# A change to a kernel

A Trainium2 kernel in raw Bass. Each change is traced through the code before it is run; then its result is given, and at the end why.

## The inputs

From the reference program:

~~~python
D_MODEL = 1024
BATCH = 1
SEQ = 512
DEPTH = 2
CHUNK = 64
N_B_LAYERS = DEPTH // 2
N_A_LAYERS = DEPTH - N_B_LAYERS
SSM_EXPAND = 2
SSM_D_INNER = SSM_EXPAND * D_MODEL
SSM_HEAD_DIM = 64
SSM_HEADS = SSM_D_INNER // SSM_HEAD_DIM
SSM_GROUPS = 8
SSM_HEADS_PER_GROUP = SSM_HEADS // SSM_GROUPS
SSM_STATE = 128
SSM_CONV = 4
SSM_CONV_DIM = SSM_D_INNER + 2 * SSM_GROUPS * SSM_STATE
SSM_IN_DIM = 2 * SSM_D_INNER + 2 * SSM_GROUPS * SSM_STATE + SSM_HEADS
SSD_CHUNK = CHUNK
DT_MIN = 0.001
DT_MAX = 0.1
DIFF_HEAD_DIM = 64
DIFF_V_DIM = 2 * DIFF_HEAD_DIM
DIFF_HEADS = D_MODEL // DIFF_V_DIM
DIFF_WIDTH = DIFF_HEADS * DIFF_V_DIM
KV_DIM = DIFF_HEADS * 2 * DIFF_HEAD_DIM + DIFF_WIDTH
Q_BLOCK = 128
ALIBI_MAX_EXP = 8.0
EPS = 1e-5
DEPTH_2 = 1
N_META = 16
D_MIX = D_MODEL
D_POOL = D_MIX // 4
POOL_WINDOWS = (2, 4, 8, 16)
POOL_GROUPS = len(POOL_WINDOWS)
POOL_GW = D_POOL // POOL_GROUPS
D_CONV = D_MIX // 4
CONV_K = 31
D_RNN = D_MIX - D_POOL - D_CONV
RG_HEADS = 8
def setup_inputs(seed=0):
    out = dict(first_inputs(seed))
    for name, value in second_inputs(seed + 1).items():
        if name != "x":
            out[name + "_2"] = value
    return out
def setup_inputs(seed=0):
    import zlib
    import numpy as np
    out = dict(_drawn_inputs(seed))
    spreads = {}
    factors = {'a_conv_b': 4.003,
     'kv_norm_g': 2.69,
     'b_norm_g': 2.713,
     'b_sub_g': 3.797,
     'convb_dw_b_2': 5.932,
     'convb_ln_g_2': 3.73,
     'convb_ln_b_2': 8.0,
     'rg_b_a_2': 62.382,
     'rg_b_x_2': 36.152}
    for name, (base, spread) in spreads.items():
        noise = np.random.default_rng([zlib.crc32(name.encode()), seed]).standard_normal(out[name].shape)
        drawn = base * np.exp(spread * noise) if base else spread * noise
        out[name] = __import__('jax').numpy.asarray(drawn.astype(out[name].dtype))
    for name, factor in factors.items():
        out[name] = (out[name] * factor).astype(out[name].dtype)
    return out
~~~

## The kernel

This version passes the check below. Parts that the changes do not touch are left out, as marked.

~~~python
import math
from contextlib import ExitStack
import concourse.bass as bass
from concourse import mybir
ALU = mybir.AluOpType
ACT = mybir.ActivationFunctionType
AX = mybir.AxisListType
F32 = mybir.dt.float32
F32R = mybir.dt.float32r
P = 128
D = 1024
KT = D // P
SEQ = 512
META = 16
T2 = SEQ + META
HALF2 = T2 // 2
NT = SEQ // P
GROUPS = 8
HPG = 4
DINNER = 2048
CONV_DIM = 4096
# ... lines 22 to 24 left out
DW_K = 31
POOL_PAD = 16
U_DT = 0
U_MAMBA = 1
U_WOUT = U_MAMBA + 6 * GROUPS
U_ATT = U_WOUT + 16
U_BOUT = U_ATT + 4 * HEADS
U_IN2 = U_BOUT + 8
# ... lines 33 to 36 left out
M_MAMBA = 1
# ... lines 38 to 43 left out
C_GROUP = 0
GW = 24
C_ANORM = C_GROUP + GW * GROUPS
C_KVN = C_ANORM + 8
C_BN = C_KVN + 8
C_FIN = C_BN + 8
# ... lines 50 to 57 stand in the diff
C_LNG = C_DWB + 2
C_LNB = C_LNG + 2
C_RGW = C_LNB + 2
# ... lines 61 to 65 left out
K_ID = 0
# ... lines 67 to 71 left out
class Lin:
    def __init__(self, c, k=0, reg=None):
        self.c, self.k, self.reg = c, k, reg
    def __add__(self, n):
        return Lin(self.c + n, self.k, self.reg)
    def __sub__(self, n):
        return self + (-n)
    def __mul__(self, n):
        return Lin(self.c * n, self.k * n, self.reg)
    @property
    def half(self):
        assert self.k % 2 == 0
        return Lin(self.c // 2, self.k // 2, self.reg)
    @property
    def par(self):
        assert self.k % 2 == 0
        return self.c % 2
    @property
    def v(self):
        return self.c if self.reg is None or self.k == 0 else self.reg * self.k + self.c
class Steps:
# ... lines 93 to 101 left out
    def mark(self, ins):
        self(ins)
        self.wait()
# ... lines 105 to 114 left out
def build(nc, t):
    with ExitStack() as ctx:
        def sb(name, shape, dt=F32):
            return ctx.enter_context(nc.sbuf_tensor(name, shape, dt))
# ... lines 119 to 121 left out
        a_hi = sb("a_hi", [P, KT, T2], F32R)
        a_lo = sb("a_lo", [P, KT, T2], F32R)
# ... lines 124 to 126 left out
        rt = sb("rt", [P, T2])
        par = sb("par", [P, NPAR])
# ... lines 129 to 137 left out
        bnag = sb("bnag", [P, NT, 2])
        cst = sb("cst", [P, 3])
        stat = sb("stat", [P, 96])
        psum = ctx.enter_context(nc.psum_tensor("psum", [P, 8, 512], F32))
# ... lines 142 to 145 left out
        def place(*shape, at=None):
            at = top[0] if at is None else at
            n = math.prod(shape)
            top[0] = at + n
            assert top[0] <= ARENA, top[0]
            v = arena[:, at:at + n]
            if len(shape) == 2:
                v = v.rearrange("p (a b) -> p a b", a=shape[0])
            if len(shape) == 3:
                v = v.rearrange("p (a b c) -> p a b c", a=shape[0], b=shape[1])
            return v
        one, eps1, eps2 = cst[:, 0:1], cst[:, 1:2], cst[:, 2:3]
        ident = con[:, K_ID:K_ID + P]
        causal = con[:, K_CAUSAL:K_CAUSAL + P]
        decay_in = place(HPG, NT, P, at=0)
        MIX = top[0]
# ... lines 162 to 174 left out
        gun = place(2, SEQ)
        tok = place(3, NT, 32)
        gsq = place(2, SEQ, at=MIX)
# ... lines 178 to 184 stand in the diff
        ssq2 = place(T2)
        asc = place(2 * P * 10, at=0)
        awt = place(10, P)
        aq = place(2, SEQ, at=KT * T2)
# ... lines 189 to 216 left out
        ft = place(SEQ, at=6 * T2)
        fs = place(SEQ)
        osb = place(NT, D)
        gout = place(D)
        S = {}
        for name in (
# ... lines 223 to 230 stand in the diff
            "sq_ready ss_ready nst_ready ah_ready al_ready nsd_ready nrs_ready nrb_ready nrt_ready bh_ready bl_ready "
            "sc_ready scs_ready mx_ready ex_ready w_ready wt_tp wt_ready vt_tp vt_ready sg_ready o_ready osd_ready "
            "on_ready ont_ready og_ready oh_ready ol_ready "
# ... lines 234 to 241 left out
        def bank(i):
            return psum[:, i, :]
# ... lines 244 to 251 left out
        def stat_at(c, n=NT, rows=P):
            return stat[0:rows, c:c + n]
        X_SUM, X_SD, X_RS = 0, 4, 8
# ... lines 255 to 261 left out
        def _(sp):
            def load(u, w, k0, col):
                if u.reg is not None or u.c >= 2:
# ... lines 265 to 280 stand in the diff
                group(Lin(3, 2, i))
            for k in range(2):
                for m in range(4):
                    load(Lin(U_WOUT + 4 * k + m), t["a_w_out"], k * KT, Lin(m * P))
            with sp.Fori(0, 2) as i:
# ... lines 286 to 295 left out
            for half in range(2):
                for p in range(4):
                    u = Lin(U_BOUT + 4 * half + p)
                    sp.wait_ge(S["lo_ready"], u.c - 1)
# ... lines 300 to 302 left out
            for n, c in enumerate(IN2_TILES):
                if n >= 12:
                    sp.wait_ge(S["unit_done"], U_IN2 + n - 1)
# ... lines 306 to 326 left out
            for n in range(16):
                u = Lin(U_LAST + n)
                sp.wait_ge(S["lo_ready"], u.c - 1)
# ... lines 330 to 332 left out
            for i in range(NT):
                for f, ready in ((0, "left_done"), (1, "out_done")):
                    sp.wait_ge(S[ready], i + 1)
                    sp.dma_start(t["out"][P * i:P * i + P, SEQ * f:SEQ * f + SEQ],
                                 osb[:, i, SEQ * f:SEQ * f + SEQ]).then_inc(S[f"out{f}"], 16)
            for f in range(2):
                sp.wait_ge(S[f"out{f}"], 16 * NT)
        @block.gpsimd
        def _(pool):
            pool.dma_start(par[:, C_ANORM:C_KVN], t["params"][:, C_ANORM:C_KVN]).then_inc(S["anorm_in"], 16)
# ... lines 343 to 349 stand in the diff
            pool.wait_ge(S["acs_out"], 16)
            pool.wait_ge(S["xsum_ready"], NT)
            pool.wait_ge(S["x_tp"], KT)
            def spread(g):
                pool.dma_start(decay_in.rearrange("p h c l -> p (h c l)"),
                               t["acs"][ds((g * HPG).v, HPG), :].rearrange("h l -> (h l)").partition_broadcast(P)
                               ).then_inc(S["ab_in"], 16)
            def exponents(s):
# ... lines 358 to 361 left out
                nc.gpsimd.tensor_tensor(mix, decay_in, gacs.rearrange("p (c h) -> p h c", h=HPG).unsqueeze(3)
                                        .to_broadcast([P, HPG, NT, P]), ALU.subtract).then_inc(S["seg_ready"], 1)
# ... lines 364 to 368 left out
            pool.wait_ge(S["tok_ready"], 1)
# ... lines 370 to 388 left out
        def _(pe):
            mm, tp = nc.tensor.matmul, nc.tensor.transpose
            def tile_of(u, m, xh, xl, wide, k0=0, first=True, last=True, ks=range(KT), ready=None,
                        begin=None, end=None, lo="lo_ready"):
                begin = ks[0] == 0 if begin is None else begin
                end = ks[-1] == KT - 1 if end is None else end
                if first and begin and (m.reg is not None or m.c >= 2):
                    pe.wait_ge(S["acc_read"], (m - 1).v)
                pe.wait_ge(S[lo], 1 if lo == "half_lo" else (u + 1).v)
                if wide:
                    outs = [(psum[:, 2 * m.par + a, 0:HALF2], HALF2 * a, HALF2) for a in range(2)]
                else:
                    outs = [(acc(m), 0, SEQ)]
                for i, k in enumerate(ks):
                    if ready is not None:
                        pe.wait_ge(S[ready[0]], ready[1] + i)
                    for n, (wv, xv) in enumerate(((w_hi, xh), (w_hi, xl), (w_lo, xh))):
                        for out, c0, cn in outs:
                            ins = mm(out, wv[:, u.par, k, :], xv[:, k0 + k, c0:c0 + cn],
                                     start=(first and begin and i == 0 and n == 0),
                                     stop=(last and end and i == len(ks) - 1 and n == 2), skip_group_check=True)
                if end:
                    ins.then_inc(S["unit_done"], 1)
            def sums(out, v, tiles, ready):
                for i, (c0, cn) in enumerate(tiles):
                    ins = mm(out[0:cn, i:i + 1], v[:, c0:c0 + cn], one, start=True, stop=True,
                             skip_group_check=True)
                ins.then_inc(ready, 1)
            def spread(out, col, tiles, ready):
                for i, (c0, cn) in enumerate(tiles):
                    ins = tp(out[:, c0:c0 + cn], col[0:cn, i:i + 1].to_broadcast([cn, P]), ident[0:cn, 0:cn])
                ins.then_inc(ready, 1)
# ... lines 421 to 429 stand in the diff
                    if k % 2 == 0:
                        pe.wait_ge(S[f"x_in{k // 2}"], 16)
                    if k >= 6:
                        pe.wait_ge(S["x_lo"], k - 5)
                        pe.wait_ge(S["x_cpv" if k == 6 else "x_cpa"], 1)
# ... lines 435 to 459 stand in the diff
                    pe.wait_ge(S["u_ready"], s.v)
                for c in range(NT):
                    for j in range(2):
                        ins = tp(bank(4 + c // 2)[:, 256 * (c % 2) + P * j:256 * (c % 2) + P * j + P],
                                 sx[:, 2 + j, P * c:P * c + P], ident)
# ... lines 465 to 499 left out
            def group(g):
                u, m, s = g * 6 + U_MAMBA, g * 6 + M_MAMBA, g - 1
                tile_of(u, m, a_hi, a_lo, False)
                ssd_turn(s)
                tile_of(u + 1, m + 1, a_hi, a_lo, False)
                ssd_states(s)
                tile_of(u + 2, m + 2, a_hi, a_lo, False)
                ssd_y(s)
                tile_of(u + 3, m + 3, a_hi, a_lo, False)
                tile_of(u + 4, m + 4, a_hi, a_lo, False)
                group_sums(s)
                tile_of(u + 5, m + 5, a_hi, a_lo, False, ks=range(6))
                group_spread(s)
                tile_of(u + 5, m + 5, a_hi, a_lo, False, ks=range(6, KT))
            def first_group(j):
                tile_of(Lin(U_MAMBA + j), Lin(M_MAMBA + j), a_hi, a_lo, False)
            def turn_steps(v, at, ready=None):
                for c in range(NT):
                    ins = tp(bank(6)[:, at + 32 * c:at + 32 * c + 32], v[96:128, P * c:P * c + P],
# ... lines 519 to 528 stand in the diff
            pe.wait_ge(S["x_cpa"], 4)
            pe.wait_ge(S["tab_in"], 16)
            for c in range(NT):
                ins = mm(bank(7)[96:128, P * c:P * c + P], tok[:, 1, c, :], causal, start=True, stop=True,
                         skip_group_check=True)
            ins.then_inc(S["dt_cum"], 1)
            first_group(4)
            first_group(5)
            pe.wait_ge(S["dt_endexp"], 1)
            turn_steps(dts[6], 0)
            turn_steps(dts[7], P, "dt_tp")
# ... lines 540 to 548 left out
            def wout_first(j, k, ks=range(KT)):
                u = Lin(U_WOUT + 4 * k + j)
                pe.wait_ge(S["lo_ready"], (u + 1).v)
                for n in ks:
                    for i, (wv, xv) in enumerate(((w_hi, b_hi), (w_hi, b_lo), (w_lo, b_hi))):
                        ins = mm(bank((1, 0, 2, 3)[j]), wv[:, u.par, n, :], xv[:, k * KT + n, 0:SEQ],
                                 start=(k == 0 and n == 0 and i == 0), stop=(k == 1 and n == KT - 1 and i == 2),
                                 skip_group_check=True)
# ... lines 557 to 613 left out
            def head(n, attend=True, finish=True):
                u, m, s, f = n * 4 + U_ATT, n * 4 + M_ATT, n - 1, n - 2
                first = n.reg is None and n.c == 0
                def proj(j, ks=range(KT)):
                    tile_of(u + j, m + j, *((a_hi, a_lo) if j < 2 else (b_hi, b_lo)), False, ks=ks,
                            ready={0: ("al_ready", 1), 2: ("bl_ready", 1)}.get(j) if first else None)
# ... lines 620 to 713 left out
            for k in range(KT):
                ins = mm(bank(5)[0:META, 0:1], sqm[:, k, :], one, start=(k == 0), stop=(k == KT - 1),
                         skip_group_check=True)
# ... lines 717 to 722 left out
            def in2_gate(n, ks=range(KT)):
                u, m = Lin(U_IN2 + n), Lin(M_IN2 + n)
                if ks[0] == 0:
                    pe.wait_ge(S["acc_read"], (m - 1).v)
                    pe.wait_ge(S["hi_ready"], (u + 1).v)
                for k in ks:
                    ins = mm(bank(2 * m.par), w_raw[:, u.par, k, :], h[:, k, META:T2],
                             start=(k == 0), stop=(k == KT - 1), skip_group_check=True)
                if ks[-1] == KT - 1:
                    ins.then_inc(S["unit_done"], 1)
# ... lines 733 to 765 left out
            in2_gate(12)
            pe.wait_ge(S["dw_ready"], 2)
            pe.wait_ge(S["acc_read"], M_IN2 + 10)
            for i, (c0, cn) in enumerate(TOKENS1):
                for j in range(2):
# ... lines 771 to 784 stand in the diff
                    ins = mm(bank(6 + j), pwt[:, k, j, :], dwo[:, k, 0:SEQ],
                             start=(k == 0), stop=(k == 1), skip_group_check=True)
            ins.then_inc(S["pwm_ready"], 1)
# ... lines 788 to 795 left out
            pe.wait_ge(S["acc_read"], m.c - 1)
            pe.wait_ge(S["hi_ready"], u.c + 1)
# ... lines 798 to 804 left out
            ins.then_inc(S["unit_done"], 1)
# ... lines 806 to 869 left out
        def _(act):
            own = Steps(act, S["act_own"])
            ac = nc.scalar.activation
            def hi(u):
                act.wait_ge(S[f"raw{u.par}"], (u.half * 16 + 16).v)
                if u.reg is not None or u.c >= 2:
                    act.wait_ge(S["unit_done"], (u - 1).v)
                ac(w_hi[:, u.par, :, :], w_raw[:, u.par, :, :], ACT.Copy).then_inc(S["hi_ready"], 1)
            def whole(u):
                act.wait_ge(S[f"raw{u.par}"], (u.half * 16 + 16).v)
                for k in range(KT):
                    ins = ac(w_raw[:, u.par, k, :], w_raw[:, u.par, k, :], ACT.Copy, scale=gfm[:, k:k + 1])
                ins.then_inc(S["hi_ready"], 1)
            def root(out, in_, eps, scale, ready):
                ac(out, in_, ACT.Sqrt, scale=scale, bias=eps[0:out.shape[0], :]).then_inc(ready, 1)
            def turned_high(ks):
                for k in ks:
                    act.wait_ge(S["x_tp"], k + 1)
                    ac(a_hi[:, k, 0:SEQ], bank(2 + k % 6), ACT.Copy,
                       scale=par[:, C_ANORM + k:C_ANORM + k + 1]).then_inc(S["x_hi"], 1)
            def turned_copies(ks):
                for k in ks:
                    act.wait_ge(S["x_lo"], k + 1)
                    ac(h[:, k, META:T2], bank(2 + k % 6), ACT.Copy).then_inc(S["x_cpa"], 1)
            def token_squares(i):
                ac(b_hi[:, 2 * i:2 * i + 2, 0:SEQ], x_tok[:, i, :].rearrange("p (a b) -> p a b", a=2), ACT.Square,
                   accum_out=stat[:, X_SUM + i:X_SUM + i + 1]).then_inc(S["xsum_ready"], 1)
            act.wait_ge(S["consts_set"], 5)
# ... lines 898 to 921 stand in the diff
                act.wait_ge(S["acc_read"], (g * 6 + (M_MAMBA + j + 1)).v)
                ac(conv[:, j % 2, :], pre[:, 3:3 + SEQ], ACT.Identity, scale=gconv[:, 5 * j + 3:5 * j + 4],
                   bias=gconv[:, 5 * j + 4:5 * j + 5]).then_inc(S["tap_ready"], 1)
            def silu(g, j):
# ... lines 926 to 928 left out
                else:
                    act.wait_ge(S["acc_read"], (g * 6 + (M_MAMBA + j + 1)).v)
# ... lines 931 to 942 left out
            def token_decays(s):
                for r in range(HPG):
                    rows = slice(64 * (r % 2), 64 * (r % 2) + 64)
# ... lines 946 to 958 left out
            def group(g):
                u, s = g * 6 + U_MAMBA, g - 1
                hi(u + 2)
                first_tap(g, 0)
                decays(s)
                hi(u + 3)
                first_tap(g, 1)
                token_decays(s)
                silu(g, 0)
                hi(u + 4)
                first_tap(g, 2)
                act.wait_ge(S["y_ready"], (s + 1).v)
                silu(g, 1)
                hi(u + 5)
                output_squares(s)
                first_tap(g, 3)
                silu(g, 2)
                hi(u + 6)
                silu(g, 3)
                silu(g, 4)
                group_root(s)
                output_high(s)
                hi(u + 7)
                silu(g, 5)
            g, u = Lin(0), Lin(U_MAMBA)
            hi(u + 2)
            first_tap(g, 0)
# ... lines 986 to 993 stand in the diff
            hi(u + 4)
            first_tap(g, 2)
            silu(g, 2)
            hi(u + 5)
            first_tap(g, 3)
            act.wait_ge(S["dt_acs"], 2)
            ac(dts[7][96:128, :], dts[7][96:128, :], ACT.Exp).then_inc(S["dt_endexp"], 1)
# ... lines 1001 to 1004 left out
            act.wait_ge(S["dt_tp"], 1)
            ac(tok[:, 0, :, :].rearrange("p b c -> p (b c)"), bank(6)[:, 0:P], ACT.Copy).then_inc(S["tok_ready"], 1)
# ... lines 1007 to 1013 left out
            def wout_tile(m, j, prep=True):
# ... lines 1015 to 1017 left out
                act.wait_ge(S["acc_read"], (m + (M_WOUT + 1)).v)
# ... lines 1019 to 1044 left out
            act.wait_ge(S["unit_done"], U_WOUT + 14)
# ... lines 1046 to 1048 left out
            root(stat_at(N_SD), bank(7)[:, 0:NT], eps1, 1.0 / D, S["nsd_ready"])
            act.wait_ge(S["nrb_ready"], 1)
            ac(rt[:, 0:SEQ], bank(6), ACT.Copy).then_inc(S["nrt_ready"], 1)
            b_operand(range(4, KT))
            act.wait_ge(S["lam_sum"], 1)
# ... lines 1054 to 1059 stand in the diff
                act.wait_ge(S["mx_ready"], (s * NT + (q + 1)).v)
                own.mark(ac(stat_at(A_NB + 2 * q, 2), stat_at(A_MX + 2 * q, 2), ACT.Copy, scale=-0.125))
                for i in range(2):
# ... lines 1063 to 1180 left out
            def first_tap_long(j):
                act.wait_ge(S["acc_read"], M_IN2 + 2 * j + 2)
                at = C_DWW + DW_K * j + DW_K - 1
                ac(dwo[:, j, :], cu[:, j, DW_K - 1 + META:DW_K - 1 + T2], ACT.Identity, scale=par[:, at:at + 1],
                   bias=par[:, C_DWB + j:C_DWB + j + 1]).then_inc(S["tap0_ready"], 1)
            def first_tap_short(j):
                act.wait_ge(S["acc_read"], M_IN2 + 5 + j)
                at = C_RGW + 4 * j + 3
# ... lines 1189 to 1286 left out
            for n in (10, 11):
                act.wait_ge(S["unit_done"], U_LAST + 8)
                for i in (2 * n - 20, 2 * n - 19):
                    ac(osb[:, i, SEQ:D], bank(4 + i), ACT.Square, accum_out=stat_at(O_LEFT + i, 1)).then_inc(S["left_sq"], 1)
# ... lines 1291 to 1301 left out
        def _(dve):
            own = Steps(dve, S["dve_own"])
            tt, ts, stt, cp = (nc.vector.tensor_tensor, nc.vector.tensor_scalar, nc.vector.scalar_tensor_tensor,
# ... lines 1305 to 1307 left out
            def lo(u):
                dve.wait_ge(S["hi_ready"], (u + 1).v)
                tt(w_lo[:, u.par, :, :], w_raw[:, u.par, :, :], f32(w_hi[:, u.par, :, :]), ALU.subtract
# ... lines 1311 to 1317 stand in the diff
                own.mark(tt(z, e, w, ALU.mult))
                own.mark(tt(z2, z, z, ALU.mult))
                own.mark(ts(out, z2, 1.0 / (2 * LOG1P_TERMS + 1), None, ALU.mult))
# ... lines 1321 to 1323 left out
            def log1p_end(z, mx, out):
                own.mark(stt(out, out, 1.0, z, ALU.add, ALU.mult))
                own.mark(stt(out, out, 2.0, mx, ALU.mult, ALU.add))
            nc.vector.memset(rt[:, 0:P + 256], 0.0).then_inc(S["warm_set"], 1)
            nc.vector.memset(stat[:, :], 1.0).then_inc(S["consts_set"], 1)
            nc.vector.memset(pre[:, 0:3], 0.0).then_inc(S["consts_set"], 1)
# ... lines 1330 to 1335 stand in the diff
                    dve.wait_ge(S["x_hi"], k + 1)
                    stt(a_lo[:, k, 0:SEQ], bank(2 + k % 6), par[:, C_ANORM + k:C_ANORM + k + 1],
                        f32(a_hi[:, k, 0:SEQ]), ALU.mult, ALU.subtract).then_inc(S["x_lo"], 1)
            def turned_copies(ks):
                for k in ks:
                    dve.wait_ge(S["x_tp"], k + 1)
                    cp(h[:, k, META:T2], bank(2 + k % 6)).then_inc(S["x_cpv"], 1)
# ... lines 1343 to 1370 stand in the diff
                    own(cp(gconv[:, :], par[:, ds((g * GW + C_GROUP).v, 20)]))
                dve.wait_ge(S["unit_done"], (g * 6 + (U_MAMBA + j + 1)).v)
                if j < 4:
                    if g.reg is not None or g.c + j > 0:
                        dve.wait_ge(S["pre_silu"], (g * 4 + j).v)
                    tt(pre[:, 3:3 + SEQ], acc(m), rt[:, 0:SEQ], ALU.mult).then_inc(S["acc_read"], 1)
                    return
                dve.wait_ge(S["silu_done"], (n - 1).v)
                tt(conv[:, j % 2, :], acc(m), rt[:, 0:SEQ], ALU.mult).then_inc(S["acc_read"], 1)
            def taps_of(g, j):
                c = conv[:, j % 2, :]
                w = [gconv[:, 5 * j + k:5 * j + k + 1] for k in range(3)]
                dve.wait_ge(S["tap_ready"], (g * 4 + (j + 1)).v)
                own.mark(stt(c, pre[:, 2:2 + SEQ], w[2], c, ALU.mult, ALU.add))
                own.mark(stt(c, pre[:, 1:1 + SEQ], w[1], c, ALU.mult, ALU.add))
                stt(c, pre[:, 0:SEQ], w[0], c, ALU.mult, ALU.add).then_inc(S["pre_silu"], 1)
            g, u = Lin(0), Lin(U_MAMBA)
            evacuate_in(g, 0)
            lo(u + 2)
# ... lines 1390 to 1400 stand in the diff
            log1p_terms(z2, step, range(LOG1P_TERMS - 1, 0, -1))
            own.mark(stt(step, step, 1.0, z, ALU.add, ALU.mult))
            stt(step, step, 2.0, pos, ALU.mult, ALU.add).then_inc(S["dt_tok"], 1)
# ... lines 1404 to 1406 left out
            dve.wait_ge(S["dt_cum"], 1)
            ts(d[6], bank(7)[rows, :], stat[rows, EA:EA + 1], -1.0, ALU.mult, ALU.mult).then_inc(S["dt_acs"], 1)
            dve.wait_ge(S["dt_acs"], 1)
# ... lines 1410 to 1412 left out
            ins.then_inc(S["dt_acs"], 1)
# ... lines 1414 to 1418 left out
            dve.wait_ge(S["dt_tp"], 1)
            dve.wait_ge(S["tok_ready"], 1)
            tt(tok[:, 2, :, :].rearrange("p b c -> p (b c)"), bank(6)[:, P:2 * P], step, ALU.mult
               ).then_inc(S["dt_tok"], 1)
            dve.wait_ge(S["dt_tok"], 2)
# ... lines 1424 to 1480 left out
            def group(g):
                u, s = g * 6 + U_MAMBA, g - 1
                group_columns(s)
                evacuate_in(g, 0)
                lo(u + 2)
                taps_of(g, 0)
                weigh_x(s)
                evacuate_in(g, 1)
                lo(u + 3)
                weigh_pairs(s)
                states(s)
                taps_of(g, 1)
                evacuate_in(g, 2)
                lo(u + 4)
                taps_of(g, 2)
                output(s)
                evacuate_in(g, 3)
                lo(u + 5)
                taps_of(g, 3)
                evacuate_in(g, 4)
                lo(u + 6)
                norm(s)
                normed(s)
                evacuate_in(g, 5)
                lo(u + 7)
                output_low(s)
# ... lines 1507 to 1561 left out
            def evacuate(n, j):
                dve.wait_ge(S["unit_done"], (n * 4 + (U_ATT + j + 1)).v)
                if n.reg is not None or n.c > 0:
                    if j == 1:
                        dve.wait_ge(S["vt_tp"], n.v)
                    if j == 3:
                        dve.wait_ge(S["sg_ready"], n.v)
                dst = (ak[:, n.par, :], afm, aq[:, n.par, :], agt)[j]
                tt(dst, acc(n * 4 + (M_ATT + j)), rt[:, 0:SEQ], ALU.mult).then_inc(S["acc_read"], 1)
            def biased(s, q):
                n, at = P * (q + 1), P * q * (q + 1)
# ... lines 1573 to 1580 left out
            def weigh(s, q):
                n, at = P * (q + 1), P * q * (q + 1)
# ... lines 1583 to 1714 left out
            own.mark(nc.vector.reciprocal(stat_at(N_R2, 5), stat_at(N_SD, 5)))
            tt(stat_at(N_R2), stat_at(N_R2), stat_at(N_RS), ALU.mult).then_inc(S["nrs_ready"], 1)
            own(nc.vector.memset(cu[:, :, 0:DW_K - 1], 0.0))
            own(nc.vector.memset(cxp[:, 0:3], 0.0))
# ... lines 1719 to 1726 stand in the diff
                j, k = taps.pop(0)
                src = cu[:, j, DW_K - 1 - k + META:DW_K - 1 - k + T2]
                at = C_DWW + DW_K * j + DW_K - 1 - k
                if k == 1:
                    dve.wait_ge(S["tap0_ready"], j + 1)
                else:
                    own.upto(last[j])
                ins = stt(dwo[:, j, :], src, par[:, at:at + 1], dwo[:, j, :], ALU.mult, ALU.add)
                if k == DW_K - 1:
                    ins.then_inc(S["dw_ready"], 1)
                else:
                    own(ins)
                    last[j] = own.n
            def short_conv(j):
                c = xc[:, j, :]
                for k in (2, 1, 0):
# ... lines 1743 to 1748 left out
                    at = C_RGW + 4 * j + k
# ... lines 1750 to 1811 left out
            def layer_norm_shift():
                dve.wait_ge(S["ln_sd"], 1)
                own.mark(nc.vector.reciprocal(stat_at(N_RS), stat_at(N_SD)))
                stt(stat_at(N_R2), bnag[:, :, 0], -1.0, stat_at(N_RS), ALU.mult, ALU.mult).then_inc(S["ln_shift"], 1)
            def evacuate(n):
                dve.wait_ge(S["unit_done"], U_IN2 + n + 1)
                if n in (1, 3):
                    tt(halves(cu[:, n // 2, DW_K - 1:DW_K - 1 + T2]), acc2(Lin(M_IN2 + n)), halves(bvt), ALU.mult
                       ).then_inc(S["acc_read"], 1)
                elif n < 10:
                    if n < 4:
                        dst = bgt
                    elif n < 8:
                        if n > 4:
                            dve.wait_ge(S["xc_ready"], n - 4)
                        dst = cxp[:, 3:3 + T2]
                    else:
                        dst = plp[:, n - 8, POOL_PAD:POOL_PAD + T2]
                    tt(halves(dst), acc2(Lin(M_IN2 + n)), halves(rr), ALU.mult).then_inc(S["acc_read"], 1)
                else:
                    tt(cg[:, n - 10, META:T2], bank(2 * Lin(M_IN2 + n).par), rr[:, META:T2], ALU.mult
                       ).then_inc(S["acc_read"], 1)
# ... lines 1834 to 1860 stand in the diff
            layer_norm_sums()
            one_minus_a2(2)
# ... lines 1863 to 1872 stand in the diff
            for i, k in enumerate((2, 3, 0, 1)):
                dve.wait_ge(S["yh_ready"], KT + 1 + i)
                tt(b_lo[:, k, 0:SEQ], yf[k], f32(b_hi[:, k, 0:SEQ]), ALU.subtract).then_inc(S["yl_ready"], 1)
            rnn_low(0)
            rnn_low(1)
            def out2_tile(m):
                own.mark(stt(row(h, m, META, T2), row(h, m, META, T2), par[:, ds((m + C_FIN).v, 1)],
                             rt[:, META:T2], ALU.mult, ALU.mult))
                dve.wait_ge(S["unit_done"], (m + (U_OUT2 + 1)).v)
                hm = row(h, m, META, T2)
                tt(hm, hm, acc(m + M_OUT2), ALU.add).then_inc(S["acc_read"], 1)
                if m.reg is None and m.c == 0:
                    u = Lin(U_OUT2 + 2)
                    for i, (hi, ready) in enumerate((("half_hi", "half_lo"), ("hi_ready", "lo_ready"))):
                        dve.wait_ge(S[hi], u.c + 1 if i else 1)
                        tt(w_lo[:, u.par, 4 * i:4 * i + 4, :], w_raw[:, u.par, 4 * i:4 * i + 4, :],
                           f32(w_hi[:, u.par, 4 * i:4 * i + 4, :]), ALU.subtract).then_inc(S[ready], 1)
# ... lines 1890 to 1893 left out
                stt(row(a_lo, m, 0, SEQ), row(h, m, META, T2), par[:, ds((m + C_MLP).v, 1)],
                    f32(row(a_hi, m, 0, SEQ)), ALU.mult, ALU.subtract).then_inc(S["al_ready"], 1)
# ... lines 1896 to 1956 left out
def ssd_cols(g):
    return [g * P + 2 * DINNER, g * P + (2 * DINNER + D), g * 256 + DINNER, g * 256 + (DINNER + P),
            g * 256, g * 256 + P]
# ... lines 1960 to 1968 left out
def constants():
# ... lines 1970 to 1975 left out
    for t in range(2):
        for half in range(2):
            w = windows[half, t]
            rows = slice(64 * half, 64 * half + 64)
# ... lines 1980 to 1989 left out
def kernel(**inputs):
# ... lines 1991 to 1994 left out
    par = np.zeros((P, NPAR), np.float32)
# ... lines 1996 to 2005 left out
    for at, name in ((C_ANORM, "a_norm_g"), (C_KVN, "kv_norm_g"), (C_BN, "b_norm_g"), (C_FIN, "final_norm_g"),
                     (C_MIX, "mix_norm_g_2"), (C_MLP, "mlp_norm_g_2"), (C_SUBG, "b_sub_g"), (C_PSC, "pool_scale_2"),
                     (C_DWB, "convb_dw_b_2"), (C_LNG, "convb_ln_g_2"), (C_LNB, "convb_ln_b_2"),
# ... lines 2009 to 2015 stand in the diff
    for j in range(4):
        par[:, C_RGW + 4 * j:C_RGW + 4 * j + 4] = x["rg_conv_w_2"][0][:, P * j:P * j + P].T
    bd = np.zeros((P, 10, P), np.float32)
    for at, name, n in ((0, "pool_w_2", 4), (2, "rg_w_a_2", 8), (6, "rg_w_x_2", 8)):
        for k in range(n):
            o = 64 * (k % 2)
            bd[o:o + 64, at + k // 2, o:o + 64] = x[name][0][k]
    arrays = {
# ... lines 2024 to 2030 stand in the diff
    nc = bacc.Bacc("TRN2", target_bir_lowering=False, num_devices=1)
    t = {k: nc.dram_tensor(k, v.shape, F32, kind="ExternalInput").ap() for k, v in arrays.items()}
    t["acs"] = nc.dram_tensor("acs", (32, SEQ), F32, kind="Internal").ap()
    t["out"] = nc.dram_tensor("out", (SEQ, D), F32, kind="ExternalOutput").ap()
# ... lines 2035 to 2037 left out
~~~

## The check

Each version is built for the chip and then run in the instruction-level simulator with its race detector on. The run must end, and the outputs must be finite and agree with the reference within bounds. A version can fail by a data race, a semaphore race, a deadlock, NaN or inf, wrong values, a read of memory that it has not written, or a refusal by the build. The simulator fills memory that was never written with NaN and refuses most reads of bytes that still belong to an earlier tile. The race detector takes semaphore waits and drains, with what follows from them, as order. Queue order serves between TensorE's matmuls and transposes, except in the row-tile case below; on another engine it does not order a compute instruction's write after an earlier compute instruction's read, whatever the distance. It also counts as data races, when nothing orders them, two engines on one PSUM bank and 32-partition quadrant, reads included; two matmuls from different row tiles of one tiling mode into one bank and quadrant; and two Pool instructions in which different Q7 cores both read or both write the same 16 partitions, the cores being counted from each operand's start partition. A wait on an engine's compute instruction covers its earlier compute instructions. Most reads of SBUF or PSUM bytes last written under another tensor's name are refused, padding included.

## Change 1, to the kernel above

~~~diff
--- before.py
+++ after.py
@@ -50,8 +50,7 @@
 C_MIX = C_FIN + 8
 C_MLP = C_MIX + 8
 C_SUBG = C_MLP + 8
-C_DTB = C_SUBG + 1
-C_ALOG = C_DTB + 1
+C_ALOG = C_SUBG + 1
 C_PSC = C_ALOG + 1
 C_DWW = C_PSC + 2
 C_DWB = C_DWW + 2 * DW_K
@@ -178,7 +177,9 @@
         yoff = place(2, SEQ - P, at=MIX)
         x_tok = place(NT, D, at=0)
         dts = [place(SEQ, at=DTS + SEQ * i) for i in range(8)]
-        meta_tok = place(D, at=MIX + 4 * SEQ)
+        wdt = dts[5][:, 0:KT * 32].rearrange("p (a b) -> p a b", a=KT)
+        dtb = dts[5][:, KT * 32:KT * 32 + 32]
+        dtr = dts[5][:, KT * 32 + 32:KT * 32 + 32 + P]
         sq = place(2, T2, at=0)
         sq2 = place(2, T2)
         ssq = place(T2)
@@ -223,8 +224,8 @@
             "anorm_in par_in con_in tab_in x_in0 x_in1 x_in2 x_in3 meta_in lam_in dist_in bd_in pw_in raw0 raw1 ab_in acs_out gout_in out0 out1 "
             "hi_ready lo_ready unit_done acc_read part_done "
             "act_own dve_own pool_own seg_ready relu_done "
-            "consts_set warm_set x_tp x_hi x_lo x_cpv x_cpa meta_tp meta_cp xsum_ready xsd_ready rs_ready rb_ready rt_ready "
-            "dt_pre dt_x dt_exp dt_tok dt_cum dt_acs dt_endexp dt_tp tok_ready gt_ready tap_ready "
+            "consts_set warm_set x_tp x_hi x_lo x_cpv x_cpa dtw_ready xsum_ready xsd_ready rs_ready rb_ready rt_ready "
+            "dt_done dt_pre dt_x dt_row dt_exp dt_tok dt_cum dt_acs dt_endexp dt_tp tok_ready gt_ready tap_ready "
             "pre_silu silu_done mexp_ready dec_ready e_ready tpx_ready cb_ready bt_ready xw_ready m_ready "
             "st_ready s_ready y_ready u_ready gsq_ready gadd_ready gst_ready gsd_ready grs_ready grb_ready un_ready uh_ready "
             "ul_ready "
@@ -265,16 +266,19 @@
                     sp.wait_ge(S["lo_ready"], (u - 1).v)
                 src = w.rearrange("(k p) m -> p k m", p=P)[:, k0:k0 + KT, ds(col.v, P)]
                 sp.dma_start(w_raw[:, u.par, :, :], src).then_inc(S[f"raw{u.par}"], 16)
-            def group(g):
-                for j, c in enumerate(ssd_cols(g)):
+            def group(g, j0=0):
+                for j, c in list(enumerate(ssd_cols(g)))[j0:]:
                     load(g * 6 + (U_MAMBA + j), t["a_w_in"], 0, c)
             sp.dma_start(ident, t["consts"][:, K_ID:K_ID + P]).then_inc(S["con_in"], 16)
             for i in range(4):
+                if i == 1:
+                    load(Lin(U_MAMBA), t["a_w_in"], 0, ssd_cols(Lin(0))[0])
                 if i == 2:
-                    load(Lin(U_DT), t["a_w_in"], 0, Lin(DINNER + CONV_DIM + 32 - P))
+                    sp.dma_start(wdt, t["w_dt"]).then_inc(S["raw0"], 16)
                 sp.dma_start(x_tok[:, :, 256 * i:256 * i + 256], t["x"].rearrange("(t p) d -> p t d", p=P)
                              [:, :, 256 * i:256 * i + 256]).then_inc(S[f"x_in{i}"], 16)
-            group(Lin(0))
+            sp.wait_ge(S["raw0"], 16)
+            group(Lin(0), 1)
             group(Lin(1))
             with sp.Fori(0, 3) as i:
                 group(Lin(2, 2, i))
@@ -343,7 +347,8 @@
             pool.wait_ge(S["x_in3"], 16)
             for c0, c1 in ((0, C_ANORM), (C_KVN, NPAR)):
                 pool.dma_start(par[:, c0:c1], t["params"][:, c0:c1]).then_inc(S["par_in"], 16)
-            pool.dma_start(meta_tok[0:META, :], t["meta_tokens_2"]).then_inc(S["meta_in"], 16)
+            pool.dma_start(dtb, t["a_dt_bias"].partition_broadcast(P)).then_inc(S["par_in"], 16)
+            pool.dma_start(h[:, :, 0:META], t["meta_t"]).then_inc(S["meta_in"], 16)
             pool.dma_start(con[:, K_CAUSAL:NCONST], t["consts"][:, K_CAUSAL:NCONST]).then_inc(S["tab_in"], 16)
             pool.wait_ge(S["dt_acs"], 1)
             pool.dma_start(t["acs"], dts[6][96:128, :]).then_inc(S["acs_out"], 16)
@@ -421,9 +426,11 @@
             TOKENS1 = TOKENS2[:NT]
             def warm(n):
                 for _ in range(n):
-                    mm(bank(1)[:, 0:256], rt[:, 0:P], rt[:, P:P + 256], start=True, stop=True, skip_group_check=True)
+                    ins = mm(bank(1)[:, 0:256], rt[:, 0:P], rt[:, P:P + 256], start=True, stop=True,
+                             skip_group_check=True)
+                return ins
             pe.wait_ge(S["warm_set"], 1)
-            warm(4)
+            warm(4).then_inc(S["unit_done"], 1)
             pe.wait_ge(S["con_in"], 16)
             def turn_x(ks):
                 for k in ks:
@@ -435,25 +442,30 @@
                     for i in range(NT):
                         ins = tp(bank(2 + k % 6)[:, P * i:P * i + P], x_tok[:, i, P * k:P * k + P], ident)
                     ins.then_inc(S["x_tp"], 1)
+            def dt_products():
+                pe.wait_ge(S["x_cpa"], 2)
+                for k in range(KT):
+                    pe.wait_ge(S["x_cpa" if k % 2 else "x_cpv"], k // 2 + 1)
+                    c = slice(32 * (k % 4), 32 * (k % 4) + 32)
+                    ins = mm(bank(5)[c, :], wdt[:, k, :], h[:, k, META:T2], start=k < 4, stop=k >= 4,
+                             skip_group_check=True)
+                ins.then_inc(S["dt_done"], 1)
             for k in (0, 2, 4):
                 turn_x((k, k + 1))
                 if k < 4:
                     warm(1)
-            tile_of(Lin(U_DT), Lin(0), a_hi, a_lo, False, ks=range(4), ready=("x_lo", 1))
+            u, m = Lin(U_MAMBA), Lin(M_MAMBA)
+            tile_of(u, m, a_hi, a_lo, False, ks=range(4), ready=("x_lo", 1))
             turn_x(range(6, KT))
-            tile_of(Lin(U_DT), Lin(0), a_hi, a_lo, False, ks=range(4, KT), ready=("x_lo", 5))
-            u, m = Lin(U_MAMBA), Lin(M_MAMBA)
+            tile_of(u, m, a_hi, a_lo, False, ks=range(4, KT), ready=("x_lo", 5))
+            u, m = u + 1, m + 1
             tile_of(u, m, a_hi, a_lo, False, ks=range(3))
-            pe.wait_ge(S["meta_in"], 16)
-            pe.wait_ge(S["x_cpv"], 3)
-            for k in range(KT):
-                ins = tp(bank(6)[:, META * k:META * k + META], meta_tok[0:META, P * k:P * k + P],
-                         ident[0:META, 0:META])
-            ins.then_inc(S["meta_tp"], 1)
-            tile_of(u, m, a_hi, a_lo, False, ks=range(3, 5))
+            pe.wait_ge(S["dtw_ready"], 1)
+            dt_products()
+            tile_of(u, m, a_hi, a_lo, False, ks=range(3, 6))
             pe.wait_ge(S["rs_ready"], 1)
             spread(bank(4), stat_at(X_RS), TOKENS1, S["rb_ready"])
-            tile_of(u, m, a_hi, a_lo, False, ks=range(5, KT))
+            tile_of(u, m, a_hi, a_lo, False, ks=range(6, KT))
             def ssd_turn(s):
                 pe.wait_ge(S["silu_done"], (s * 6 + 4).v)
                 if s.reg is not None or s.c > 0:
@@ -519,10 +531,10 @@
                              con[96:128, K_ID + 96:K_ID + 128])
                 if ready:
                     ins.then_inc(S[ready], 1)
-            first_group(1)
             pe.wait_ge(S["dt_pre"], 1)
-            pe.wait_ge(S["meta_cp"], 1)
-            turn_steps(dts[0], 0, "dt_x")
+            for c in range(NT):
+                ins = tp(bank(6)[:, P * c:P * c + P], dts[0][:, P * c:P * c + P], ident)
+            ins.then_inc(S["dt_x"], 1)
             first_group(2)
             first_group(3)
             pe.wait_ge(S["dt_tok"], 1)
@@ -771,14 +783,14 @@
                     ins = tp(bank(1 + 2 * (i // 2))[:, 256 * (i % 2) + P * j:256 * (i % 2) + P * j + P],
                              dwo[:, j, c0:c0 + cn], ident)
             ins.then_inc(S["ln_tp"], 1)
-            in2_gate(13, range(4))
+            in2_gate(13, range(6))
             pe.wait_ge(S["ln_ready"], 1)
             pe.wait_ge(S["rga_ready"], 4)
             for j in range(2):
                 for i, (c0, cn) in enumerate(TOKENS1):
                     ins = tp(bank(4 + j)[:, c0:c0 + cn], lnt[:, i, P * j:P * j + P], ident)
             ins.then_inc(S["lnb_tp"], 1)
-            in2_gate(13, range(4, KT))
+            in2_gate(13, range(6, KT))
             pe.wait_ge(S["cs_ready"], 2)
             for j in range(2):
                 for k in range(2):
@@ -898,24 +910,23 @@
             own(ac(stat_at(X_SD, 1), one, ACT.Sqrt))
             act.wait_ge(S["anorm_in"], 16)
             turned_high((0, 1))
-            hi(Lin(0))
+            hi(Lin(U_MAMBA))
             turned_copies((1,))
             turned_high((2, 3, 4, 5))
             for i in range(4):
                 act.wait_ge(S[f"x_in{i}"], 16)
             token_squares(0)
-            hi(Lin(1))
             turned_high((6, 7))
+            hi(Lin(U_MAMBA + 1))
+            turned_copies((3, 5, 7))
             for i in range(1, NT):
                 token_squares(i)
             act.wait_ge(S["xsum_ready"], NT)
             own.wait()
             root(stat_at(X_SD), stat_at(X_SUM), eps1, 1.0 / D, S["xsd_ready"])
-            hi(Lin(2))
-            act.wait_ge(S["par_in"], 32)
+            act.wait_ge(S["par_in"], 48)
             act.wait_ge(S["rb_ready"], 1)
             ac(rt[:, 0:SEQ], bank(4), ACT.Copy).then_inc(S["rt_ready"], 1)
-            turned_copies((3, 5, 7))
             def first_tap(g, j):
                 if g.reg is not None or g.c > 0 or j > 1:
                     act.wait_ge(S["silu_done"], (g * 6 + (j - 1)).v)
@@ -986,8 +997,8 @@
             silu(g, 0)
             hi(u + 3)
             first_tap(g, 1)
-            act.wait_ge(S["dt_x"], 1)
-            own.mark(ac(dts[1][:, 0:P], bank(6)[:, 0:P], ACT.Abs))
+            act.wait_ge(S["dt_row"], 1)
+            own.mark(ac(dts[1][:, 0:P], dtr, ACT.Abs))
             ac(dts[1][:, 0:P], dts[1][:, 0:P], ACT.Exp, scale=-1.0).then_inc(S["dt_exp"], 1)
             ac(stat[96:128, EA:EA + 1], par[96:128, C_ALOG:C_ALOG + 1], ACT.Exp).then_inc(S["dt_exp"], 1)
             silu(g, 1)
@@ -1054,6 +1065,7 @@
             ac(stat_at(LAMS, 2), stat_at(LAMS, 2), ACT.Exp).then_inc(S["lam_exp"], 1)
             own.mark(ac(spl[:, 0, :], par[:, C_LAM:C_LAM + 4], ACT.Abs))
             ac(spl[:, 0, :], spl[:, 0, :], ACT.Exp, scale=-1.0).then_inc(S["sp_exp"], 1)
+            act.wait_ge(S["meta_in"], 16)
             ac(sqm, h[:, :, 0:META], ACT.Square).then_inc(S["meta_sq"], 1)
             def exps(s, q):
                 n = P * (q + 1)
@@ -1311,7 +1323,7 @@
                    ).then_inc(S["lo_ready"], 1)
             def whole(u):
                 dve.wait_ge(S["hi_ready"], (u + 1).v)
-                nc.vector.memset(bnag[:, 0, 0:1], 0.0).then_inc(S["lo_ready"], 1)
+                nc.vector.memset(bnag[:, u.c % NT, 0:1], 0.0).then_inc(S["lo_ready"], 1)
             def log1p_start(e, w, z, z2, out):
                 own.mark(ts(w, e, 2.0, None, ALU.add))
                 own.mark(nc.vector.reciprocal(w, w))
@@ -1330,6 +1342,9 @@
             nc.vector.memset(one, 1.0).then_inc(S["consts_set"], 1)
             nc.vector.memset(eps1, EPS1).then_inc(S["consts_set"], 1)
             nc.vector.memset(eps2, EPS2).then_inc(S["consts_set"], 1)
+            nc.vector.memset(bnag[:, 0, 0:1], 0.0).then_inc(S["hi_ready"], 1)
+            nc.vector.memset(bnag[:, 1, 0:1], 0.0).then_inc(S["lo_ready"], 1)
+            nc.vector.memset(bnag[:, 2, 0:1], 0.0).then_inc(S["acc_read"], 1)
             dve.wait_ge(S["anorm_in"], 16)
             def turned_low(ks):
                 for k in ks:
@@ -1343,28 +1358,32 @@
             turned_low((0,))
             turned_copies((0,))
             turned_low((1,))
-            lo(Lin(0))
-            turned_low((2, 3, 4, 5))
-            lo(Lin(1))
-            turned_low((6, 7))
-            turned_copies((2, 4, 6))
-            dve.wait_ge(S["par_in"], 32)
+            lo(Lin(U_MAMBA))
+            turned_low(range(2, KT))
+            dve.wait_ge(S["raw0"], 16)
+            tt(wdt, wdt, par[:, C_ANORM:C_ANORM + KT].unsqueeze(2).to_broadcast([P, KT, 32]), ALU.mult
+               ).then_inc(S["dtw_ready"], 1)
+            turned_copies((2, 4))
+            lo(Lin(U_MAMBA + 1))
+            turned_copies((6,))
+            dve.wait_ge(S["par_in"], 48)
             dve.wait_ge(S["tab_in"], 16)
+            dve.wait_ge(S["meta_in"], 16)
             own(tt(gfm[:, :], par[:, C_FIN:C_FIN + KT], par[:, C_MIX:C_MIX + KT], ALU.mult))
             own(ts(spl[:, 5, 0:1], par[:, C_SUBG:C_SUBG + 1], 1.0 - LAMBDA_INIT, None, ALU.mult))
             dve.wait_ge(S["xsd_ready"], 1)
             nc.vector.reciprocal(stat_at(X_RS), stat_at(X_SD)).then_inc(S["rs_ready"], 1)
-            dve.wait_ge(S["meta_tp"], 1)
-            cp(h[:, :, 0:META], bank(6)[:, 0:KT * META].rearrange("p (a b) -> p a b", a=KT)
-               ).then_inc(S["meta_cp"], 1)
             rows = slice(96, 128)
             d = [v[rows, :] for v in dts]
-            lo(Lin(2))
-            dve.wait_ge(S["rt_ready"], 1)
-            dve.wait_ge(S["unit_done"], 1)
-            tt(d[0], psum[rows, 0, :], rt[rows, 0:SEQ], ALU.mult).then_inc(S["acc_read"], 1)
-            dve.wait_ge(S["acc_read"], 1)
-            ts(d[0], d[0], par[rows, C_DTB:C_DTB + 1], None, ALU.add).then_inc(S["dt_pre"], 1)
+            dve.wait_ge(S["dt_done"], 1)
+            cp(dts[0], bank(5)).then_inc(S["dt_pre"], 1)
+            def time_steps():
+                steps = dtr.rearrange("p (t f) -> p t f", t=NT)
+                dve.wait_ge(S["dt_x"], 1)
+                own.mark(nc.vector.tensor_reduce(steps, bank(6).rearrange("p (t c f) -> p t f c", t=NT, c=4),
+                                                 AX.X, ALU.add))
+                own.mark(tt(steps, steps, stat_at(X_RS).unsqueeze(2).to_broadcast([P, NT, 32]), ALU.mult))
+                tt(steps, steps, dtb.unsqueeze(1).to_broadcast([P, NT, 32]), ALU.add).then_inc(S["dt_row"], 1)
             def evacuate_in(g, j):
                 n, m = g * 6 + j, g * 6 + (M_MAMBA + j)
                 if j == 0:
@@ -1390,11 +1409,12 @@
             taps_of(g, 0)
             evacuate_in(g, 1)
             lo(u + 3)
+            time_steps()
             e, pos, z, z2 = (dts[i][:, 0:P] for i in (1, 2, 3, 4))
             step = tok[:, 1, :, :].rearrange("p b c -> p (b c)")
             taps_of(g, 1)
             dve.wait_ge(S["dt_exp"], 2)
-            own(ts(pos, bank(6)[:, 0:P], 0.0, None, ALU.max))
+            own(ts(pos, dtr, 0.0, None, ALU.max))
             log1p_start(e, z, z, z2, step)
             evacuate_in(g, 2)
             lo(u + 4)
@@ -1719,8 +1739,8 @@
             own(nc.vector.memset(plp[:, :, 0:POOL_PAD], 0.0))
             own.wait()
             dve.wait_ge(S["rr_ready"], 2)
-            taps = ([(0, k) for k in range(1, 8)] + [(1, k) for k in range(1, 4)]
-                    + [(j, k + 8 - 4 * j) for k in range(23) for j in range(2)] + [(1, k) for k in range(27, DW_K)])
+            taps = ([(0, k) for k in range(1, 12)] + [(1, k) for k in range(1, 4)]
+                    + [(j, k + 12 - 8 * j) for k in range(19) for j in range(2)] + [(1, k) for k in range(23, DW_K)])
             assert sorted(taps) == [(j, k) for j in range(2) for k in range(1, DW_K)], taps
             last = [0, 0]
             def long_tap():
@@ -1834,27 +1854,32 @@
             def gated(j):
                 dve.wait_ge(S["bg_ready"], j + 1)
                 own.mark(tt(bvt, bgt, rr, ALU.mult))
-            TAPS = {1: 2, 2: 5, 3: 3, 4: 1, 5: 1, 6: 1, 7: 1, 8: 8, 9: 10, 10: 16}
+            def long_taps(n):
+                for _ in range(n):
+                    long_tap()
+            TAPS = {1: 4, 2: 5, 3: 3, 4: 1, 5: 1, 6: 1, 7: 1, 8: 5, 9: 10, 10: 12}
             for n in range(11):
                 evacuate(n)
+                if n == 2:
+                    long_taps(2)
                 if 1 <= n < 8:
                     lo(Lin(U_IN2 + n + 2))
-                if n >= 8:
-                    whole(Lin(U_IN2 + n + 2))
                 if n == 0:
                     gated(0)
                     dve.wait_ge(S["rr_ready"], 3)
                 if 4 <= n < 8:
                     short_conv(n - 4)
                 if n == 8:
+                    long_taps(3)
                     one_minus_a2(0)
                     one_minus_a2(1)
-                for _ in range(TAPS.get(n, 0)):
-                    long_tap()
+                long_taps(TAPS.get(n, 0))
                 if n == 2:
                     gated(1)
                 if n == 8:
                     scans(0)
+                if n >= 8:
+                    whole(Lin(U_IN2 + n + 2))
             evacuate(11)
             whole(Lin(U_IN2 + 13))
             evacuate(12)
@@ -1863,10 +1888,10 @@
             one_minus_a2(3)
             layer_norm_shift()
             window_means()
+            evacuate(13)
             dve.wait_ge(S["hi_ready"], U_OUT2 + 1)
             nc.vector.memset(stat[:, DEC + 1:DEC + 2], 0.0).then_inc(S["lo_ready"], 1)
             scans(2)
-            evacuate(13)
             for j in range(4):
                 rnn_out(j)
             lo(Lin(U_OUT2 + 1))
@@ -2009,7 +2034,6 @@
                      (C_RGB, "rg_conv_b_2"), (C_BA, "rg_b_a_2"), (C_BX, "rg_b_x_2"), (C_LAM, "rg_lambda_2")):
         v = x[name].reshape(-1, P).T
         par[:, at:at + v.shape[1]] = v
-    par[96:, C_DTB] = x["a_dt_bias"][0]
     par[96:, C_ALOG] = x["a_a_log"][0]
     for j in range(2):
         par[:, C_DWW + DW_K * j:C_DWW + DW_K * j + DW_K] = x["convb_dw_w_2"][0][:, P * j:P * j + P].T
@@ -2024,7 +2048,8 @@
         "x": x["x"][0], "a_w_in": x["a_w_in"][0], "a_w_out": x["a_w_out"][0], "w_kv": x["w_kv"],
         "b_w_in": x["b_w_in"][0], "b_w_out": x["b_w_out"][0], "w_in_2": x["w_in_2"][0], "w_out_2": x["w_out_2"][0],
         "w_up_2": x["w_up_2"][0], "w_down_2": x["w_down_2"][0], "b_lambda": x["b_lambda"],
-        "meta_tokens_2": x["meta_tokens_2"], "convb_pw_w_2": x["convb_pw_w_2"][0],
+        "meta_t": x["meta_tokens_2"].T.reshape(KT, P, META).transpose(1, 0, 2), "a_dt_bias": x["a_dt_bias"],
+        "w_dt": x["a_w_in"][0][:, DINNER + CONV_DIM:].reshape(KT, P, 32).transpose(1, 0, 2), "convb_pw_w_2": x["convb_pw_w_2"][0],
         "final_norm_g_2": x["final_norm_g_2"], "params": par, "blockdiag": bd, "consts": constants(), "dist": distances(),
     }
     arrays = {k: np.ascontiguousarray(v) for k, v in arrays.items()}
~~~

### Trace

1. The hunks in order:
 - Constants: C_DTB goes, so later columns move by one.
 - Arena: `meta_tok` goes; `wdt` (256 words), `dtb` (32) and `dtr` (128) come in `dts[5]`.
 - Semaphores: `meta_tp`/`meta_cp` go; `dtw_ready`, `dt_done`, `dt_row` come.
 - SP: U_MAMBA is loaded early, `wdt` comes on raw0, then a wait on raw0, then `group(Lin(0), 1)`.
 - Pool: `dtb` on par_in, `meta_t` straight into `h`.
 - PE: `warm(4)` increments unit_done; `dt_products` writes bank 5; tiles 1 and 2 run early; four transposes into bank 6; the in2_gate(13) split moves to 6.
 - ACT: `hi` and copies are reordered, par_in 48, `dtr` is read, a meta_in wait is added.
 - DVE: three dummy memsets stand for U_DT, `wdt` is scaled, the old dt evacuation goes together with its waits, `time_steps` is added.
 - DVE, second layer: taps, `whole` and evacuate(13) move.
 - Host: `w_dt`, `meta_t` and `a_dt_bias` arrays.

2. Does dropping unit 0 break the counts? U_MAMBA = 1 and M_MAMBA = 1.
 - unit_done: `warm(4).then_inc` gives 1 and tile 1 gives 2. `evacuate_in(g, 0)` waits for 2.
 - acc_read: the dummy gives 1, and tile m = 2 waits for m - 1 = 1.
 - lo_ready: the dummy gives 1, `lo(1)` gives 2, and PE tile 1 waits for 2.
 - Loads: u = 2 waits for lo_ready 1, u = 3 for 2.
 The counts agree.

3. hi_ready is now raised by DVE (dummy) and ACT. Can `hi(1)` and `hi(2)` meet the wait for 2 without the dummy? Between them ACT runs `turned_copies((1,))`, which waits for `x_lo` 2. That is a DVE instruction after the dummy. So `hi(2)` follows the dummy, and the wait for 2 means exactly the dummy and `hi(1)`. Closed.

4. raw0 carries `wdt` first (16). SP runs `sp.wait_ge(S["raw0"], 16)` before it loads u = 2. `hi(2)` waits for half*16+16 = 32. No two DMAs are in flight on that semaphore. U_MAMBA uses raw1 and 16.

5. `wdt` + `dtb` + `dtr` = 416 words, within the 512 of `dts[5]`. The value of DTS is on a left-out line, so overlap with `x_tok` cannot be settled here. `wdt` is read by DVE after raw0 16, and by PE after dtw_ready. The scale reads C_ANORM columns after anorm_in. `dtb` arrives on par_in, and DVE waits for 48.

6. Bank 5 held x tile k = 3. `dt_products` starts with `x_cpa` ≥ 2. ACT's copies run in the order 1, 3, 5, 7, so 2 means k = 3, and that copy itself waited for `x_lo` 4. All readers of bank 5 are finished. Inside the loop k = 0 waits x_cpv 1, k = 1 x_cpa 1, k = 4 x_cpv 3, k = 6 x_cpv 4, k = 7 x_cpa 4. DVE raises x_cpv for 0, 2, 4, 6. Good.

7. Accumulation: outputs lie at partitions 0, 32, 64, 96. k = 0..3 start and k = 4..7 add in the same quadrant. By the Trainium skill's page on PSUM, the start flag clears its bank only over the quadrants written, so the four groups do not disturb each other. All eight use the full 128 rows, hence one row tile.

8. Does the new early part deadlock? PE tile 1 needs `lo(1)` and x_lo 1..4. Then turn_x(6, 7) needs x_lo 1, 2, x_cpv 1, x_cpa 1, all issued before. `turned_low(range(2, KT))` needs x_hi up to 8; ACT gets there after x_tp 8. `lo(2)` needs `hi(2)`, which needs unit_done 1 from the warm matmuls and raw0 32. Tile 2 then passes. `dt_products` gets x_cpa from ACT after `hi(2)`, and x_cpv 4 after `lo(2)`. No cycle.

9. Values: `cp(dts[0], bank(5))`, then transposes put token p of block t at bank 6 column 128t + 32c + f. The reduce over c with "p (t c f) -> p t f c" gives the eight-k sum; the X_RS column t and `dtb` follow. `w_dt` [P, 8, 32] and `meta_t` [P, 8, 16] match their targets. `a_dt_bias` is indexed `[0]` in the old host code, so it has a leading 1; how the builder treats that extra dimension in the broadcast is not printed.

10. Waits that went with the removed DVE block: meta_tp, `rt_ready` 1, unit_done 1, acc_read 1. The block held `dve.wait_ge(S["rt_ready"], 1)` before its own read of `rt`. Which later DVE instruction reads `rt`, and what orders it now? The new DVE stream is: wait xsd_ready; reciprocal → rs_ready; wait dt_done; `cp(dts[0], bank(5))`; then `evacuate_in(g, 0)`. That does the `gconv` copy, waits for unit_done 2, skips pre_silu since g.c + j = 0, and runs `tt(pre[:, 3:3 + SEQ], acc(m), rt[:, 0:SEQ], ALU.mult)`.

11. The writer is ACT: `act.wait_ge(S["rb_ready"], 1)` then `ac(rt[:, 0:SEQ], bank(4), ACT.Copy).then_inc(S["rt_ready"], 1)`. Does any of the DVE waits imply it?
 - xsd_ready is ACT's root, issued before the `rt` copy.
 - unit_done 2 is tile 1 on PE, before the spread.
 - dt_done is raised before tile 2's k = 3..5, and only after those does PE run `spread(bank(4), ..., S["rb_ready"])`.
 - par_in, tab_in and meta_in are DMAs.
 None follows the copy. The body of `evacuate_in` is fully printed between the hunk and the kernel text, so no wait is hidden there. The Trainium skill's overview says that engines are parallel and ordered only by semaphores. The read and ACT's write are unordered.

12. Which comes first in time? rs_ready starts both chains. DVE has one 512-column copy and the `gconv` copy to do. PE must still run the four transposes, possibly part of tile 2 too, and ACT the copy from bank 4. DVE will usually read early. Of `rt`, only columns 0:384 have been set, by the warm memset to 0.0; columns 384:512 would be unwritten. NaN in `pre` is the companion symptom of the same fault.

13. The rest, briefly. `time_steps` waits dt_x, and ACT waits dt_row before `dtr`. The taps: j = 0 is 1..11 then 12..30, j = 1 is 1..3, 4..22, 23..30, complete. Pops: 4+2+5+3+1+1+1+1+3+5+10+12 = 48; the other pops stand on left-out lines. ACT's square of h's meta columns waits for meta_in.

14. The fault met first is the lost `rt_ready` wait: the first evacuation of group 0 reads `rt` with nothing ordering it against ACT's write, on every schedule. The race detector should report it as a data race on SBUF; an early unwritten read or NaN is the next likeliest label. The leading dimension of the bias broadcast is only a possibility.

Verdict before the run: it fails with a data race (chance of passing: 4 in 100).

### Result

The version read memory that it had not written, or went out of bounds.

~~~text
RuntimeError: Attempt to read data for sbuf tensor rt (id: 14) accessed memory that's partially uninitialized
~~~

## Trying a fix

Steps 10 to 12 found it. The message's `rt` (id: 14) is the operand `rt[:, 0:SEQ]` of `evacuate_in(g, 0)`; "partially uninitialized" fits columns 384:512, beyond the warm memset. DVE must again wait for `rt_ready` 1, best before its first reader, leaving the bank 5 copy free.

~~~diff
--- before.py
+++ after.py
@@ -1405,4 +1405,5 @@
                 stt(c, pre[:, 0:SEQ], w[0], c, ALU.mult, ALU.add).then_inc(S["pre_silu"], 1)
             g, u = Lin(0), Lin(U_MAMBA)
+            dve.wait_ge(S["rt_ready"], 1)
             evacuate_in(g, 0)
             lo(u + 2)
~~~

ACT's full write of `rt` now precedes the first evacuation and all later DVE readers. The wait closes no cycle: `rs_ready` and the x_cpv copies come earlier on DVE, and tile 2 needs only the dummy acc_read 1 and lo(2). The remaining risk is a fault hidden behind this stop: the arena placement of `dts[5]`, or the reordered `whole`, taps and evacuate(13) of the second layer, whose partners stand on left-out lines. Chance of passing: 82 in 100.

The patched version passed the check.

The run confirms that the wait closes the fault, and the check finds no second one behind it; the patched version was not run on a chip. It cures the fault. The `gconv` copy now also waits for ACT's `rt`; a wait inside `evacuate_in`, before its `tt`, would free it. "tile 2 needs only the dummy acc_read 1 and lo(2)" is too narrow: its k = 3..5 part also stands behind `dtw_ready` and `dt_products`, and its k = 6, 7 part behind `rs_ready`. What DVE gives to these comes before the new wait, so there is still no cycle.

## Why change 1 failed

The rule that decides the case is the check's: a read such as this `tt`'s of memory that was never written is refused, even where only part of the range is unwritten. The message does not name the reader; the run with the wait in place bears out the `tt`. Before the change, the deleted block's own wait covered this later read through DVE's order. The Trainium skill's overview calls unsynchronized access by two engines a real hazard, so a chip could multiply by zeros and stale bytes (not run).

The trace in hindsight. Steps 10 and 11 reached the cause; step 14 chose the wrong label for it. It put "the race detector should report it" first and called the unwritten read only "the next likeliest label".

Step 12 already held the deciding facts: the short DVE chain before the read, and the columns that the warm memset leaves out. The check refuses such bytes at the read itself. Step 14 assumed without checking that the race report would come before that refusal.

Step 12's "NaN in `pre`" is wrong for the same reason: the run ended at the refused read.

Step 9 left the leading dimension of `a_dt_bias` open, and step 5 left the arena placement open. The patched version has both unchanged and passes, so neither fails the check.

To carry over. When a block is deleted or replaced, list each wait in it and find every later instruction that relied on it, on that engine or through it on another. If the read can run early, compare the columns written so far with those read: a partly written tile can be refused as uninitialized where a race was expected.
